# A change to a kernel

A Trainium2 kernel in Tile. Each change is traced through the code before it is run; then its result is given, and at the end why.

## The inputs

From the reference program:

~~~python
D_MODEL = 1024
BATCH = 1
SEQ = 256
DEPTH = 2
GRID_W = 64
CTX_LEN = 256
HEAD_DIM = 64
ROPE_THETA = 10000.0
A_HEADS = 6
A_KV_HEADS = 2
B_CH = 256
CONV_W = 31
C_HEADS = 6
C_KV_HEADS = 2
WINDOW = 128
BLOCK = 128
A_Q = A_HEADS * HEAD_DIM
A_KV = A_KV_HEADS * HEAD_DIM
C_Q = C_HEADS * HEAD_DIM
C_KV = C_KV_HEADS * HEAD_DIM
D_MIX = A_Q + B_CH + C_Q
D_IN = A_Q + 2 * A_KV + 2 * B_CH + C_Q + 2 * C_KV
N_GROUPS = 4
EXPERTS_PER_GROUP = 8
N_EXPERTS = N_GROUPS * EXPERTS_PER_GROUP
TOP_K = 2
D_EXPERT = 512
MOE_CHUNK = 256
N_MOD = 6
EPS = 1e-6
ATTN_SCALE = HEAD_DIM ** -0.5
kernel_name = "hymba_diffusion_hybrid_hmoe"
_drawn_inputs = setup_inputs
def setup_inputs(seed: int = 0) -> dict:
    key = jax.random.key(seed)
    ks = jax.random.split(key, 32)
    f32 = jnp.float32
    def nrm(k, shape, scale):
        return jax.random.normal(k, shape, f32) * scale
    D = D_MODEL
    return {
        "x": nrm(ks[0], (BATCH, SEQ, D), 1.0),
        "c": nrm(ks[1], (BATCH, D), 1.0),
        "ctx": nrm(ks[2], (BATCH, CTX_LEN, D), 1.0),
        "c_ctx": nrm(ks[3], (D,), 1.0),
        "norm1_g": 1.0 + nrm(ks[4], (DEPTH, D), 0.05),
        "norm2_g": 1.0 + nrm(ks[5], (DEPTH, D), 0.05),
        "w_mod": nrm(ks[6], (DEPTH, D, N_MOD * D), 0.5 * D ** -0.5),
        "b_mod": nrm(ks[7], (DEPTH, N_MOD * D), 0.02),
        "w_in": nrm(ks[8], (DEPTH, D, D_IN), D ** -0.5),
        "q_norm_g": 1.0 + nrm(ks[9], (DEPTH, HEAD_DIM), 0.05),
        "k_norm_g": 1.0 + nrm(ks[10], (DEPTH, HEAD_DIM), 0.05),
        "conv_w": nrm(ks[11], (DEPTH, CONV_W, 1, B_CH), CONV_W ** -0.5),
        "conv_b": nrm(ks[12], (DEPTH, B_CH), 0.02),
        "conv_ln_g": 1.0 + nrm(ks[13], (DEPTH, B_CH), 0.05),
        "conv_ln_b": nrm(ks[14], (DEPTH, B_CH), 0.02),
        "sink": nrm(ks[15], (DEPTH, C_HEADS), 0.5),
        "w_out": nrm(ks[16], (DEPTH, D_MIX, D), D_MIX ** -0.5),
        "w_group": nrm(ks[17], (DEPTH, D, N_GROUPS), D ** -0.5),
        "b_group": nrm(ks[18], (DEPTH, N_GROUPS), 0.01),
        "w_expert": nrm(ks[19], (DEPTH, D, N_EXPERTS), D ** -0.5),
        "b_expert": nrm(ks[20], (DEPTH, N_EXPERTS), 0.01),
        "w_gate": nrm(ks[21], (DEPTH, N_EXPERTS, D, D_EXPERT), D ** -0.5),
        "w_up": nrm(ks[22], (DEPTH, N_EXPERTS, D, D_EXPERT), D ** -0.5),
        "w_down": nrm(ks[23], (DEPTH, N_EXPERTS, D_EXPERT, D), D_EXPERT ** -0.5),
        "final_g": 1.0 + nrm(ks[24], (D,), 0.05),
    }
def setup_inputs(seed=0):
    import zlib
    import numpy as np
    out = dict(_drawn_inputs(seed))
    spreads = {}
    factors = {'norm1_g': 4.501,
     'q_norm_g': 8.0,
     'k_norm_g': 8.0,
     'conv_b': 7.155,
     'conv_ln_g': 4.529,
     'conv_ln_b': 8.0,
     'sink': 8.0,
     'b_group': 5.672,
     'b_expert': 5.447}
    for name, (base, spread) in spreads.items():
        noise = np.random.default_rng([zlib.crc32(name.encode()), seed]).standard_normal(out[name].shape)
        drawn = base * np.exp(spread * noise) if base else spread * noise
        out[name] = __import__('jax').numpy.asarray(drawn.astype(out[name].dtype))
    for name, factor in factors.items():
        out[name] = (out[name] * factor).astype(out[name].dtype)
    return out
~~~

## The kernel

This version passes the check below. Parts that the changes do not touch are left out, as marked.

~~~python
from contextlib import ExitStack
import numpy as np
import concourse.bass as bass
import concourse.tile as tile
from concourse import mybir
from concourse.bass import ds
from concourse._compat import with_exitstack
F32 = mybir.dt.float32
F32R = mybir.dt.float32r
BF = mybir.dt.bfloat16
I32 = mybir.dt.int32
AF = mybir.ActivationFunctionType
OP = mybir.AluOpType
AX = mybir.AxisListType
ET = mybir.EngineType
PSUM = bass.MemoryType.PSUM
D = 1024
KC = D // 128
SEQ = 256
DEPTH = 2
HD = 64
NG, EPG, NE = 4, 8, 32
DE = 512
CONV_W = 31
PAD = CONV_W // 2
CAP = 64
EPS = 1e-6
SCALE = HD ** -0.5
NEG = -1.0e30
@with_exitstack
def trunk(ctx: ExitStack, tc: tile.TileContext, t_in, rope, out, cfg):
    nc = tc.nc
    pe, ve, sc, gp, sp = nc.tensor, nc.vector, nc.scalar, nc.gpsimd, nc.sync
    (x_d, c_d, ctx_d, cctx_d, n1_d, n2_d, wmod_d, bmod_d, win_d, qg_d, kg_d, cw_d, cb_d, lg_d, lb_d,
     sink_d, wout_d, wgrp_d, bgrp_d, wexp_d, bexp_d, wgate_d, wup_d, wdown_d, fg_d) = t_in
    ring = ctx.enter_context(tc.tile_pool(name="ring", bufs=1))
    per = ctx.enter_context(tc.tile_pool(name="per", bufs=1))
    sm = ctx.enter_context(tc.tile_pool(name="sm", bufs=2))
    rt = ctx.enter_context(tc.tile_pool(name="rt", bufs=1))
    k4 = ctx.enter_context(tc.tile_pool(name="k4", bufs=cfg["k4"]))
    k2 = {t: ctx.enter_context(tc.tile_pool(name="k2" + t, bufs=n)) for t, n in cfg["k2"].items() if t != "a"}
    ps2 = ctx.enter_context(tc.tile_pool(name="ps2", bufs=2, space=PSUM))
    ps1 = ctx.enter_context(tc.tile_pool(name="ps1", bufs=4, space=PSUM))
    ctx.enter_context(tc.manual_schedule(engines={ET.SP}))
    def K4(name, shape=(128, 1024), dt=F32):
        return k4.tile(list(shape), dt, tag="k4", name=name)
    def K2(name, shape=(128, 512), dt=F32, tag="t"):
        t = k2[tag].tile([shape[0], 256 if tag == "m" else 512], dt, tag="k2" + tag, name=name)
        n = int(np.prod(shape[1:]))
        t = t[:, :n]
        if len(shape) == 3:
            t = t.rearrange("p (a b) -> p a b", a=shape[1])
        elif len(shape) == 4:
            t = t.rearrange("p (a b c) -> p a b c", a=shape[1], b=shape[2])
        return t
    def P2(name, dt=F32):
        return ps2.tile([128, 2, 512], dt, tag="p2", name=name)
    def P1(name, dt=F32):
        return ps1.tile([128, 512], dt, tag="p1", name=name)
    turn = [0]
    def slot(name):
        turn[0] += 1
        return ring.tile([128, 2048], F32, tag=f"ring{turn[0] % cfg['ring']}", name=name)
    def load_k(src, name):
        f = src.shape[1]
        t = slot(name)
        v = t[:, :src.shape[0] // 128 * f].rearrange("p (k f) -> p k f", f=f)
        sp.dma_start(v, src.rearrange("(k p) f -> p k f", p=128))
        return v
    def load_k4(src, name):
        v = K4(name, (128, src.shape[0] // 128, src.shape[1]))
        sp.dma_start(v, src.rearrange("(k p) f -> p k f", p=128))
        return v
    def load_rows(rows, name):
        t = slot(name)
        v = t[:, :rows.shape[1] * rows.shape[2]].rearrange("p (k f) -> p k f", f=rows.shape[2])
        sp.dma_start(v, rows)
        return v
    def load_rows_two(srcs, name):
        vs = [slot(name).rearrange("p (k f) -> p k f", f=512) for _ in srcs]
        for b in range(2):
            for v, src in zip(vs, srcs):
                sp.dma_start(v[:, 2 * b:2 * b + 2], src[b] if isinstance(src, list) else src[:, 2 * b:2 * b + 2])
        return [lambda k, v=v: v[:, k] for v in vs]
    def load_two(srcs, name):
        vs = [slot(name).rearrange("p (k f) -> p k f", f=512) for _ in srcs]
        for b in range(2):
            for v, src in zip(vs, srcs):
                sp.dma_start(v[:, 2 * b:2 * b + 2], src[256 * b:256 * b + 256].rearrange("(k p) f -> p k f", p=128))
        return [lambda k, v=v: v[:, k] for v in vs]
    def load_1024(src, name):
        if src.shape[1] == 512:
            a, b = load_two([src[:512]], name)[0], load_two([src[512:]], name)[0]
            return lambda k: (a if k < 4 else b)(k % 4)
        a = load_k(src[:512], name + "a")
        b = load_k(src[512:], name + "b")
        return lambda k: (a if k < 4 else b)[:, k % 4, :]
    jp = K2("jp", (128, 128), I32)
    gp.iota(jp, pattern=[[1, 128]], base=0, channel_multiplier=-1)
    ident = per.tile([128, 128], F32, name="ident")
    ve.tensor_scalar(ident, jp, 0.0, None, op0=OP.is_equal)
    identr = per.tile([128, 128], F32R, name="identr")
    ve.tensor_copy(identr, ident)
    identb = per.tile([128, 128], BF, name="identb")
    ve.tensor_copy(identb, ident)
    tri = per.tile([128, 128], BF, name="tri")
    ve.tensor_scalar(tri, jp, 0.0, None, op0=OP.is_gt)
    onesb = per.tile([128, 128], BF, name="onesb")
    ve.memset(onesb, 1.0)
    ones = per.tile([128, 1], F32, name="ones")
    ve.memset(ones, 1.0)
    onesc = per.tile([128, 128], F32, name="onesc")
    ve.memset(onesc, 1.0 / 256)
    masks = per.tile([128, 2, 128], BF, name="masks")
# ... lines 115 to 118 left out
    i64 = per.tile([128, 64], F32, name="i64")
    ve.tensor_copy(i64, i64i)
    sli = per.tile([128, 1], I32, name="sli")
    gp.iota(sli[0:64], pattern=[[0, 1]], base=1, channel_multiplier=1)
    gp.iota(sli[64:128], pattern=[[0, 1]], base=1, channel_multiplier=1)
    slotid = per.tile([128, 1], F32, name="slotid")
# ... lines 125 to 128 left out
    i32 = per.tile([128, 2, 32], F32, name="i32")
    ve.tensor_copy(i32, i32i)
    eid, gid = i32[:, 0], i32[:, 1]
    half = per.tile([128, 2], F32, name="half")
# ... lines 133 to 137 left out
    i16 = per.tile([128, 16], F32, name="i16")
    ve.tensor_copy(i16, i16i)
    thr = per.tile([32, 8], F32, name="thr")
    ve.tensor_scalar(thr, i64[:32, :8], float(CAP), None, op0=OP.mult)
    upto = per.tile([32, 32], F32, name="upto")
# ... lines 143 to 147 left out
    for i in range(4):
        t = K4("xtok")
        s = x_d[0] if i < 2 else ctx_d[0]
        (sc if i % 2 else sp).dma_start(t, s[(i % 2) * 128:(i % 2) * 128 + 128, :])
        xtok.append(t)
    vec1 = K2("vec1", (128, 128), tag="w")
    sc.dma_start(vec1[0:16], n1_d.rearrange("l (k p) -> (l k) p", p=128))
# ... lines 155 to 161 left out
    rope_t = per.tile([128, 2, 2, 64], F32, name="rope")
    gqk = per.tile([128, DEPTH, 2, 64], F32, name="gqk")
    rb = per.tile([128, DEPTH, 36], F32, name="rb")
    sinkb = per.tile([128, DEPTH, 6], F32, name="sinkb")
    negsink = per.tile([128, DEPTH, 3, 2], F32, name="negsink")
    def bcast_load(t, src, n, eng=gp):
        eng.dma_start(t, bass.AP(tensor=src.tensor, offset=src.offset, ap=[[0, 128], [1, n]]))
    def small_inputs():
        sp.dma_start(rope_t, rope)
        for l in range(DEPTH):
            bcast_load(gqk[:, l, 0, :], qg_d[l], 64, sp)
            bcast_load(gqk[:, l, 1, :], kg_d[l], 64, sp)
            bcast_load(rb[:, l, 0:4], bgrp_d[l], 4, sp)
            bcast_load(rb[:, l, 4:36], bexp_d[l], 32, sp)
            bcast_load(sinkb[:, l, :], sink_d[l], 6, sp)
        gp.tensor_scalar(negsink, sinkb.rearrange("p l (j h) -> p l j h", h=2), -1.0, None, op0=OP.mult)
    def sqrt_table(after):
        sc.activation(sm.tile([128, 1], F32, name="warm"), after[:, 0:1], AF.Sqrt, scale=0.0)
# ... lines 180 to 184 left out
    scT = per.tile([128, KC, 32], F32, name="scT")
# ... lines 186 to 189 left out
    va = per.tile([128, 128], F32, name="va")
    ve.tensor_copy(va, pv[:, 0:128])
    xT = per.tile([128, KC, 512], F32, name="xT")
    ssq0 = per.tile([128, 4], F32, name="ssq0")
    for i in range(4):
        scr = K4("sqs")
        sc.activation(scr, xtok[i], AF.Square, accum_out=ssq0[:, i:i + 1])
        pt = P2("xt")
        for k in range(KC):
            pe.transpose(pt[:, k // 4, (k % 4) * 128:(k % 4) * 128 + 128], xtok[i][:, 128 * k:128 * k + 128], ident)
        dst = xT[:, :, 128 * i:128 * i + 128]
        src = pt.rearrange("p a (b f) -> p (a b) f", f=128)
        if i % 2:
# ... lines 203 to 205 left out
    vb = per.tile([128, 12], F32, name="vb")
    cw_ = per.tile([128, 124], F32, name="cw")
    cw = cw_.rearrange("p (l t h) -> p l t h", l=DEPTH, h=2)
    def conv_vectors():
        p = P1("pv23")
        pe.transpose(p[:, 0:12], vec3, ident[:12, :12])
        pe.transpose(p[:, 128:252], vec2, ident[:124, :124])
        sc.copy(vb, p[:, 0:12])
        sc.copy(cw_, p[:, 128:252])
    mod = [per.tile([128, 6, KC, 2], F32, name=f"mod{l}") for l in range(DEPTH)]
    amod = [per.tile([128, 2, KC, 2], F32, name=f"amod{l}") for l in range(DEPTH)]
    pick = ident.rearrange("p (q r) -> p q r", r=32)[:, :, 0:2]
    def mod_load(l, m, c0, nc, load=load_k):
# ... lines 219 to 223 left out
        def products(ks=range(KC * nq // 4), two=False, p=None):
            if p is None:
                p = P2("pm").rearrange("p a b -> p (a b)") if two else P1("pm")
                p = p[:, 0:n], p[:, n:n + 16]
            for k in ks:
                for q in range(4):
                    kq = k + q // nq * 4
                    c = q % nq * n
                    pe.matmul(p[0][32 * q:32 * q + 32], scT[:, kq, :], ws[128 * kq // nr][:, kq % (nr // 128), c:c + n],
                              start=k == 0, stop=k == KC * nq // 4 - 1)
            return p
        def compute(two=False, eng=gp, between=None, p=None, made=None):
# ... lines 236 to 254 left out
            if m in (1, 4):
                g = va[:, 16 * (m == 4) + 8 * l + c0:16 * (m == 4) + 8 * l + c0 + nc]
                A = amod[l][:, m // 4, c0:c0 + nc]
# ... lines 258 to 262 left out
    def fill(two=False):
        if todo:
            f = mod_load(*todo.pop(0), 0, 8)
            with tc.high_priority(offset=-cfg["fpri"]):
                f(two)
    def finish_mods(l, m):
        while todo and todo[0] <= (l, m):
            fill()
    def rstd(ssq, n, cnt, name):
        v = sm.tile([128, n], F32, name=name + "v")
        ve.tensor_scalar(v, ssq, 1.0 / cnt, EPS, op0=OP.mult, op1=OP.add)
        s = sm.tile([128, n], F32, name=name + "s")
        sc.activation(s, v, AF.Sqrt)
        r = sm.tile([128, n], F32, name=name + "r")
        ve.reciprocal(r, s)
        u = sm.tile([128, n], F32, name=name + "u")
        ve.tensor_tensor(u, r, r, op=OP.mult)
        ve.scalar_tensor_tensor(u, u, -0.5, v, op0=OP.mult, op1=OP.mult)
        ve.scalar_tensor_tensor(r, u, 1.5, r, op0=OP.add, op1=OP.mult)
        return r
    def row_bcast(p, r, n):
        for i in range(n):
            pe.transpose(p[:, 128 * i:128 * i + 128], r[:, i:i + 1].to_broadcast([128, 128]), ident)
    def modulate(l, r):
# ... lines 287 to 292 left out
        def mul(k):
            if k % 2 == 0:
                hs.append(K4("hT", (128, 2, 512), F32R))
                ls.append(K4("hL", (128, 2, 512), F32R))
            t = ts[k] = K2("hx")
            for s in range(2):
                sl = slice(256 * s, 256 * s + 256)
                ve.scalar_tensor_tensor(t[:, sl], rs[:, sl], amod[l][:, 0, k, s:s + 1], xT[:, k, sl], op0=OP.mult, op1=OP.mult)
        def scale(k):
            t = ts[k]
            for s in range(2):
                sl = slice(256 * s, 256 * s + 256)
                sc.activation(hs[k // 2][:, k % 2, sl], t[:, sl], AF.Identity, bias=mod[l][:, 0, k, s:s + 1])
        def shift(k):
            t = ts.pop(k)
            for s in range(2):
                sl = slice(256 * s, 256 * s + 256)
                ve.scalar_tensor_tensor(ls[k // 2][:, k % 2, sl], t[:, sl], mod[l][:, 0, k, s:s + 1],
                                        hs[k // 2][:, k % 2, sl].bitcast(F32), op0=OP.add, op1=OP.subtract)
        return (mul, scale, shift, lambda k, c0=0, n=512: hs[k // 2][:, k % 2, c0:c0 + n],
                lambda k, c0=0, n=512: ls[k // 2][:, k % 2, c0:c0 + n])
    def split_w(w, n, name, tag="w", eng=None):
        h = K2(name + "h", (128, n), F32R, tag)
        sc.copy(h, w)
        lo = K2(name + "l", (128, n), F32R, tag)
        (eng or cfg_eng("wl")).tensor_tensor(lo, w, h.bitcast(F32), op=OP.subtract)
        return h, lo
    class Splits:
        def __init__(self, w, n, chunks=range(KC), ahead=2, tag="w"):
            self.w, self.n, self.todo, self.made, self.tag = w, n, list(chunks), [], tag
            for _ in range(ahead):
                self.more()
        def more(self):
            if self.todo:
                self.made.append(split_w(self.w(self.todo.pop(0)), self.n, "w", self.tag))
        def next(self):
            self.more()
            return self.made.pop(0)
    def cfg_eng(key):
        pool = cfg.get(key, "v")
        count[key] = count.get(key, -1) + 1
        return {"v": ve, "g": gp}[pool[count[key] % len(pool)]]
    count = {}
    sums, ss1, early = [], [], []
    def square(k, nt):
        q = K2("sq")
        sc.activation(q[:, :nt], xT[:, k, :nt], AF.Square)
        return q
    def sum_tokens(p, part, n_tile, first, last_):
        for i in range(n_tile):
            pe.matmul(p[:, i:i + 1], part[:, 128 * i:128 * i + 128], ones, start=first and i == 0, stop=last_ and i == n_tile - 1)
    def sum_squares(n_tile, name):
        p = P1(name)
        for j, a in enumerate(sums):
            sum_tokens(p, a, n_tile, j == 0, j == len(sums) - 1)
        sums.clear()
        return p[:, :n_tile]
    cosT, sinT = rope_t[:, 0], rope_t[:, 1]
    def rope_mul(dst, src, i, nh):
        t1 = K2("t1", (128, nh, 64))
        t2 = K2("t2", (128, nh, 64))
        ve.tensor_tensor(t1, src, cosT[:, i, None, :].to_broadcast([128, nh, 64]), op=OP.mult)
        s4 = src.rearrange("p h (a b f) -> p b h a f", a=2, b=2)
        d4 = t2.rearrange("p h (a b f) -> p b h a f", a=2, b=2)
        sn = sinT[:, i].rearrange("p (a b f) -> p b a f", a=2, b=2)
        for b in range(2):
            ve.tensor_tensor(d4[:, b], s4[:, 1 - b], sn[:, b, None].to_broadcast([128, nh, 2, 16]), op=OP.mult)
        ve.tensor_tensor(dst, t1, t2, op=OP.add)
    def heads_of(ap):
        return ap.rearrange("p (h d) -> p h d", d=64)
    def head_rstd(views, nh, name):
        n = len(views)
        s = sm.tile([128, n, nh], F32, name=name + "s")
        for i, v in enumerate(views):
            q = K2("sqh", (128, nh, 64))
            sc.activation(q, v, AF.Square)
            ve.tensor_reduce(s[:, i], q, axis=AX.X, op=OP.add)
        return rstd(s.rearrange("p i h -> p (i h)"), n * nh, HD, name).rearrange("p (i h) -> p i h", h=nh)
    trans = ExitStack()
    extra = ExitStack()
    def layer(l):
        last = l == DEPTH - 1
        NT = 2 if last else 4
        N = 128 * NT
        NS = NT // 2
        w = win_d[l]
        wr = rt.tile([128, KC, 64], F32, name="wr")
        gp.memset(wr[:, :, 36:], 0.0)
        def passes(k, wh, wl):
            return ((wh, hH), (wh, hL), (wl, hH))
        wkv, wu = [], []
        def load_kv(j):
            if j % 2 == 0:
                wkv.append(slot("wkv").rearrange("p (k f) -> p k f", f=512))
            rows = w[256 * j:256 * j + 256]
            for c, c_in in ((0, 384), (256, 1536)):
                sp.dma_start(wkv[-1][:, 2 * (j % 2):2 * (j % 2) + 2, c:c + 256],
                             rows[:, c_in:c_in + 256].rearrange("(k p) f -> p k f", p=128))
        def load_u(j):
            wu.append(load_k4(w[256 * j:256 * j + 256, 640:1152], "wU"))
# ... lines 393 to 407 left out
        gpool = conv_pools.enter_context(tc.tile_pool(name=f"gpool{l}", bufs=1))
        k2["a"] = conv_pools.enter_context(tc.tile_pool(name=f"k2a{l}", bufs=cfg["k2"]["a"]))
        gpad = gpool.tile([128, 2, 2, SEQ + 2 * PAD], F32, name="gpad")
# ... lines 411 to 413 left out
        def gate(m, pa, pb):
            sg = K2("sg")
            sc.activation(sg[:, :N], pb, AF.Sigmoid)
            ve.tensor_tensor(gpad[:, m, :NS, PAD:PAD + SEQ], pa.rearrange("p (s t) -> p s t", t=SEQ),
                             sg[:, :N].rearrange("p (s t) -> p s t", t=SEQ), op=OP.mult)
            taps.extend((m, t) for t in range(CONV_W))
        def split_u(k, m):
            src = wU(k).rearrange("p (b a f) -> p a b f", b=2, a=2)[:, m]
            t = K2("wu", (128, 2, 256), F32R, "w")
            h, lo = (t[:, n].rearrange("p (b f) -> p b f", b=2) for n in range(2))
            sc.copy(h, src)
            gp.tensor_tensor(lo, src, h.bitcast(F32), op=OP.subtract)
            return t[:, 0], t[:, 1]
        def product_u(pu, k, parts):
            for b in range(2):
                for n, (ww, hh) in enumerate(passes(k, *parts)):
                    pe.matmul(pu[:, b], ww[:, 128 * b:128 * b + 128], hh(k, 0, N), start=k == 0 and n == 0,
                              stop=k == KC - 1 and n == 2)
# ... lines 432 to 445 left out
        def mul_to(k):
            while muls and muls[0] <= k:
                h_mul(muls.pop(0))
        cf = cfg["fill"][l]
        cv = cfg["cv"][l]
        def product_kv(k, wh, wl, tiles=range(4)):
            for i in tiles:
                for n, (ww, hh) in enumerate(passes(k, wh, wl)):
                    pe.matmul(pk[i], hh(k, 128 * i, 128), ww, start=k == 0 and n == 0, stop=k == KC - 1 and n == 2)
            if l > 0 and k in cf[0]:
                fill(True)
# ... lines 457 to 462 left out
            def modulation(i, work=None):
                first[i](eng=ve, between=work, p=(pm[:, 0, 128 * i:128 * i + 128], pm[:, 1, 16 * i:16 * i + 16]))
            def parts(k):
                h_scale(k)
                h_shift(k)
            def splits(k):
                sk[k] = split_w(wKV(k), 512, "w", eng=ve)
                su[k] = split_u(k, 0)
            def dummies(n):
                for _ in range(n):
                    pe.matmul(pm[:, 1, 256:512], identb, masks.rearrange("p a b -> p (a b)"), start=True, stop=True)
# ... lines 474 to 504 left out
        V = K4("V", (128, 4, 256))
# ... lines 506 to 514 left out
        def tap(m, t):
            a = ca[:, m, :N].rearrange("p (s t) -> p s t", t=SEQ)
            g = gpad[:, m, :NS, t:t + SEQ]
            wt = cw[:, l, t, m:m + 1]
            if t == 0:
                ve.tensor_scalar(a, g, wt, vb[:, 2 * l + m:2 * l + m + 1], op0=OP.mult, op1=OP.add)
            else:
                ve.scalar_tensor_tensor(a, g, wt, a, op0=OP.mult, op1=OP.add)
        def conv(n):
            for m, t in taps[:n]:
                tap(m, t)
            del taps[:n]
        phase = [0]
        def between(k):
            n = phase[0]
            with tc.manual_schedule(engines={ET.DVE}):
                for _ in range(cfg["st"][l][n][k]):
                    if todo_steps:
                        todo_steps.pop(0)()
                conv(cv[n][k])
            if k in cf[1 + n]:
                fill(n == 2)
# ... lines 537 to 553 left out
        def key_rstd():
            r = head_rstd([kn[:, 0:2] for kn in kns], 2, "rk")
            for i in range(4):
                kn = kns[i]
                ve.tensor_tensor(kn[:, 0:2], kn[:, 0:2], r[:, i, :, None].to_broadcast([128, 2, 64]), op=OP.mult)
                gp.tensor_tensor(kn[:, 0:2], kn[:, 0:2], gqk[:, l, 1, None, :].to_broadcast([128, 2, 64]), op=OP.mult)
# ... lines 560 to 579 left out
        def query_rstd():
            r = head_rstd(q0, 6, f"rq{NT}")
            for i in range(NT):
                ve.tensor_tensor(q0[i], q0[i], r[:, i, :, None].to_broadcast([128, 6, 64]), op=OP.mult)
                gp.tensor_tensor(q0[i], q0[i], gqk[:, l, 0, None, :].to_broadcast([128, 6, 64]), op=OP.mult)
# ... lines 585 to 625 left out
        def first_queries():
            pqs.append(project_q(0))
            for i in range(NT):
                qn = K2("qn", (128, 6, 64))
                sc.copy(qn, heads_of(pqs[0][i]))
                q0.append(qn)
            todo_steps.extend([query_rstd] + [lambda i=i: query_tile(0, i, phase[0] == 2) for i in range(NT)])
# ... lines 633 to 640 left out
        def conv_norm():
# ... lines 642 to 655 left out
            for m in range(2):
                ve.tensor_tensor(ca[:, m, :N], ca[:, m, :N], pr[:, :N], op=OP.mult)
                y = K2("cy")
                sc.activation(y[:, :N], ca[:, m, :N], AF.Silu, bias=vb[:, 8 + 2 * l + m:9 + 2 * l + m],
                              scale=vb[:, 4 + 2 * l + m:5 + 2 * l + m])
                sc.copy(cH[:, m, :N], y[:, :N])
                ve.tensor_tensor(cL[:, m, :N], y[:, :N], cH[:, m, :N].bitcast(F32), op=OP.subtract)
            sqrt_table(y)
        cH = K4("cH", (128, 2, 512), F32R)
        cL = K4("cL", (128, 2, 512), F32R)
        def unit(g, j, i):
            nb = 1 if i < 2 else 2
            S = P2("S")
# ... lines 669 to 678 left out
            mx = sm.tile([128, 4], F32, name="mx")[:, :n]
            ve.tensor_reduce(mx, S.rearrange("p h (b k) -> p (h b) k", b=nb), axis=AX.X, op=OP.max)
            nm = sm.tile([128, 4], F32, name="nm")[:, :n]
# ... lines 682 to 687 left out
            P = K4("P", (128, 2, 512))
            lsum = sm.tile([128, 4], F32, name="lsum")[:, :n]
            w_ = 512 // nb
            for h in range(2):
                for b in range(nb):
                    e = h * nb + b
                    sc.activation(P[:, h, w_ * b:w_ * b + w_], S[:, h, w_ * b:w_ * b + w_], AF.Exp,
                                  bias=nm[:, e:e + 1], scale=SCALE, accum_out=lsum[:, e:e + 1])
            if g == 1:
                es = sm.tile([128, 4], F32, name="es")[:, :n]
# ... lines 698 to 701 left out
            rl = sm.tile([128, 4], F32, name="rl")[:, :n]
            ve.reciprocal(rl, lsum)
            def rest():
                PT = K4("PT", (128, 2, 512))
# ... lines 706 to 734 left out
        for g in range(2):
            for j in range(3):
                for i in range(2 if last else 3):
                    ready.append(unit(g, j, i))
                    if n:
                        ready.pop(0)()
                    if later:
                        later.pop(0)()
                    n += 1
                    if n in cf[4]:
                        fill()
        ready.pop()()
        conv_norm()
        conv_pools.close()
        def mixed(c):
            if c in (3, 4):
                return cH[:, c - 3, :N], cL[:, c - 3, :N]
            g, j = c // 5, c % 5
            return qT[g](2 * j, 0, N), qT[g](2 * j + 1, 0, N)
        def chunked(a):
            return a.rearrange("t (a p k) -> t a k p", a=2, k=4)
        def bcast_row(m, s, name, of=lambda a: a):
            t = K4(name)
            p = P2(name)
            for k in range(KC):
                pe.transpose(p[:, k // 4, (k % 4) * 128:(k % 4) * 128 + 128],
                             mod[l][:, m, k, s:s + 1].to_broadcast([128, 128]), ident)
            t_ = t if of is not chunked else t.rearrange("t (a k p) -> t a k p", a=2, k=4)
            sc.copy(t_, of(p.rearrange("p a b -> p (a b)")))
            return t
        def router_bias():
            p = P1("pcb")
            for k in range(KC):
                pe.matmul(p[0:2, :64], mod[l][:, 3, k, :], wr[:, k, :], start=k == 0, stop=k == KC - 1)
            c2 = sm.tile([2, 64], F32, name="c2")
            sc.copy(c2, p[0:2, :64])
            cb = rt.tile([128, 2, 36], F32, name="cb")
            for s in range(NS):
                pe.matmul(p[:, 128 * s + 128:128 * s + 192], ident[0:2, s:s + 1].to_broadcast([2, 128]), c2, start=True, stop=True)
            ve.tensor_tensor(cb[:, :NS], p[:, 128:128 + 128 * NS].rearrange("p (s e) -> p s e", s=NS)[:, :, 0:36],
                             rb[:, l, None, :].to_broadcast([128, NS, 36]), op=OP.add)
            return cb
        uT = []
        finish_mods(l, 4)
        if last:
            finish_mods(l, 5)
        def load_wo():
            src = wout_d[l]
            t = [slot("wo").rearrange("p (c f) -> p c f", f=1024) for _ in range(4)]
            for n in range(4):
                c0, c1 = order[2 * n:2 * n + 2]
                if c1 == c0 + 1:
                    sp.dma_start(t[n], src[128 * c0:128 * c0 + 256].rearrange("(c p) f -> p c f", p=128))
                else:
                    for i, c in enumerate((c0, c1)):
                        sp.dma_start(t[n][:, i], src[128 * c:128 * c + 128])
            at = {c: (i // 2, i % 2) for i, c in enumerate(order)}
            return lambda oh, c: t[at[c][0]][:, at[c][1], 512 * oh:512 * oh + 512]
        order = (0, 1, 2, 5, 6, 7, 3, 4)
        def product(po, o4, c, w):
            mh, ml = mixed(c)
            for n, (ww, mm) in enumerate(((w[0], mh), (w[0], ml), (w[1], mh))):
                pe.matmul(po, ww[:, 128 * o4:128 * o4 + 128], mm, start=c == order[0] and n == 0, stop=c == order[-1] and n == 2)
        NB = NT // 2
        nn = 128 * NB
        U = lambda k, c0, n: uT[k // 2][:, k % 2, c0:c0 + n]
        sq_ = {}
        def residual(o, po):
            for s in range(NS):
                sl = slice(256 * s, 256 * s + 256)
                ve.scalar_tensor_tensor(xT[:, o, sl], po[:, sl], mod[l][:, 2, o, s:s + 1], xT[:, o, sl], op0=OP.mult, op1=OP.add)
            q = sq_[o] = square(o, N)
            if 0 < o < KC - 2:
                gp.tensor_tensor(sq_[0][:, :N], sq_[0][:, :N], q[:, :N], op=OP.add)
            if o % 2 == 0:
                uT.append(K4("uT", (128, 2, 512)))
            for s in range(NS):
                sl = slice(256 * s, 256 * s + 256)
                sc.activation(uT[-1][:, o % 2, sl], xT[:, o, sl], AF.Identity, scale=amod[l][:, 1, o, s:s + 1])
        def logits(k):
            for hf in range(2):
                pe.matmul(pl[64 * hf:64 * hf + 64, :nn], wrA[hf % NS][:, k, :], xT[:, k, nn * hf:nn * hf + nn],
                          start=k == 0, stop=k == KC - 1)
        sp.dma_start(wr[:, :, 0:4], wgrp_d[l].rearrange("(k p) g -> p k g", p=128))
        sp.dma_start(wr[:, :, 4:36], wexp_d[l].rearrange("(k p) g -> p k g", p=128))
        wo = load_wo()
        pp2 = [P2("pwo"), P2("pwo")]
        pre = {}
        def gate_up(m, a, e, pr):
            return (wgate_d, wup_d)[m][l, 2 * pr + e][512 * a:512 * a + 512].rearrange("(p k) f -> p k f", k=4)
        def down(a, e, pr):
            return wdown_d[l, 2 * pr + e][256 * a:256 * a + 256].rearrange("(p k) d -> p k d", k=2)
        def down_half(h, e, pr):
            return [wdown_d[l, 2 * pr + e][256 * a:256 * a + 256, 512 * h:512 * h + 512].rearrange("(p k) d -> p k d", k=2)
                    for a in range(2)]
        keys = [(p, m, a, e) for p in range(2) for m in range(3) for a in range(2) for e in range(2)]
        def weights_of(pr, m, a, e):
            return down(a, e, pr) if m == 2 else gate_up(m, a, e, pr)
        def preload():
            key = keys.pop(0)
            pre[key] = load_rows(weights_of(*key), "wp")
        def preload_k4():
            key = keys.pop(0)
            src = weights_of(*key)
            n = src.shape[1] // 2
            t = []
            for b in range(2):
                v = K4("wp", (128, n, src.shape[2]))
                sp.dma_start(v, src[:, n * b:n * b + n])
                t.append(v)
            pre[key] = t
        if cfg["xs"]:
            key = keys.pop(cfg["xk"])
            src = weights_of(*key)
            xs = extra.enter_context(tc.tile_pool(name=f"xs{l}", bufs=1)).tile([128, *src.shape[1:]], F32, name="xs")
            sp.dma_start(xs, src)
            pre[key] = xs
        late_mod = mod_load(*todo.pop(0), 0, 8) if todo else None
        for _ in range(cfg["ring"]):
            preload()
        def first_half(cs):
            for c in cs:
                w = split_w(wo(0, c), 512, "w")
                for o in range(4):
                    product(pp2[o // 2][:, o % 2, :N], o, c, w)
        first_half(order[:6])
        cb = router_bias()
        po_ = [P1("pwo") for _ in range(4)]
        for i in range(cfg["wo1"]):
            w = split_w(wo(1, order[i]), 512, "w")
            for o in range(4):
                product(po_[o][:, :N], o, order[i], w)
        first_half(order[6:])
        late = {}
        for c in order[cfg["wo1"]:]:
            t = K4("wo2", (128, 2, 512), F32R)
            sc.copy(t[:, 0], wo(1, c))
            ve.tensor_tensor(t[:, 1], wo(1, c), t[:, 0].bitcast(F32), op=OP.subtract)
# ... lines 873 to 876 left out
        for s in range(NS):
            t = K2("wrA", (128, KC, 64))
            gp.tensor_tensor(t, wr, amod[l][:, 1, :, s, None].to_broadcast([128, KC, 64]), op=OP.mult)
            wrA.append(t)
        Brow = []
        for c in order[cfg["wo1"]:4]:
            for o in range(4):
                product(po_[o][:, :N], o, c, late[c])
        for i in range(4):
            residual(i, pp2[i // 2][:, i % 2])
        Brow.append(bcast_row(3, 0, "Brow", chunked))
        pl = P2("pl")[:, 0]
        for o in range(4):
# ... lines 890 to 894 left out
            if o == 0 and NS > 1:
                Brow.append(bcast_row(3, 1, "Brow", chunked))
            if o < 3:
                logits(o)
# ... lines 899 to 912 left out
        def turned(t, ks=range(KC)):
            if t not in ht:
                ht[t] = P2("ht")
            for k in ks:
                pe.transpose(ht[t][:, k // 4, (k % 4) * 128:(k % 4) * 128 + 128], U(k, 128 * t, 128), ident)
        def tokens(t):
            hf[t] = K4("h")
            hH[t] = K4("hH", (128, 1024), F32R)
            p = ht[t].rearrange("p a b -> p (a b)")
            rows = lambda a: a.rearrange("t (a k p) -> t a k p", a=2, k=4)
            for a in range(2):
                ve.scalar_tensor_tensor(rows(hf[t])[:, a], chunked(p)[:, a], r2[:, t:t + 1], rows(Brow[t // 2])[:, a],
                                        op0=OP.mult, op1=OP.add)
            sc.copy(hH[t], hf[t])
        def low(t):
            hL[t] = K4("hL", (128, 1024), F32R)
            ve.tensor_tensor(hL[t], hf[t], hH[t].bitcast(F32), op=OP.subtract)
        turned(0, range(4))
# ... lines 931 to 936 left out
        lg = rt.tile([128, 4, 36], F32, name="lg")[:, :NT]
# ... lines 938 to 942 left out
        def T(name, n):
            i = used.setdefault(name, len(used))
            return tmp[i // 4][:, i % 4, :NT, :n]
        def T1(name):
            return rt.tile([128, 4], F32, name=name)[:, :NT]
        bc = lambda a, n: a[:, :, None].to_broadcast([128, NT, n])
        row = lambda a, n: a[:, None, :].to_broadcast([128, NT, n])
        glog, elog = lg[:, :, 0:4], lg[:, :, 4:36]
        gmx = T1("gmx")
        ve.tensor_reduce(gmx, glog, axis=AX.X, op=OP.max)
        xo = []
        def own_rows():
            for t in range(2):
                xo.append(K4("xo"))
                for a in range(2):
                    p = P1("xot")
                    for k in range(4):
                        pe.transpose(p[:, 128 * k:128 * k + 128], xT[:, 4 * a + k, 128 * t:128 * t + 128], ident)
                    sc.copy(xo[t][:, 512 * a:512 * a + 512], p)
        def first_max(v, mx, ids, n, name):
            q = T("fm", n)
            ve.tensor_tensor(q, v, bc(mx, n), op=OP.is_lt)
            ve.scalar_tensor_tensor(q, q, 64.0, row(ids, n), op0=OP.mult, op1=OP.add)
            ix = T1(name)
            ve.tensor_reduce(ix, q, axis=AX.X, op=OP.min)
            return ix
# ... lines 969 to 971 left out
        el = T("el", 32)
        ve.scalar_tensor_tensor(el, em, NEG, elog, op0=OP.mult, op1=OP.add)
        m1 = T1("m1")
        ve.tensor_reduce(m1, el, axis=AX.X, op=OP.max)
        i1 = first_max(el, m1, eid, 32, "i1")
        s1 = T("s1", 32)
        ve.tensor_tensor(s1, row(eid, 32), bc(i1, 32), op=OP.is_equal)
        if late_mod:
            late_mod()
        if last:
            own_rows()
        if last:
            for i in range(cfg["prex"]):
                key = keys.pop(0)
                src = weights_of(*key)
                v = xT[:, 4 * i:4 * i + 4].rearrange("p k f -> p (k f)").rearrange("p (k f) -> p k f", f=src.shape[2])
                sp.dma_start(v, src)
                pre[key] = v
        el2 = T("el2", 32)
        ve.scalar_tensor_tensor(el2, s1, 2 * NEG, el, op0=OP.mult, op1=OP.add)
        m2 = T1("m2")
        ve.tensor_reduce(m2, el2, axis=AX.X, op=OP.max)
        i2 = first_max(el2, m2, eid, 32, "i2")
        s2 = T("s2", 32)
        ve.tensor_tensor(s2, row(eid, 32), bc(i2, 32), op=OP.is_equal)
        sel = T("sel", 32)
        ve.tensor_tensor(sel, s1, s2, op=OP.add)
        selb = rt.tile([128, 4, 32], BF, name="selb")[:, :NT]
        ve.tensor_copy(selb, sel)
        def keep_warm(n):
            p = P1("warm")
            for _ in range(n):
                pe.matmul(p[:, 0:256], identb, masks.rearrange("p a b -> p (a b)"), start=True, stop=True)
        pp = P1("pp")
        for t in range(NT):
            for u in range(t + 1):
                pe.matmul(pp[:, 32 * t:32 * t + 32], tri if u == t else onesb, selb[:, u, :], start=u == 0, stop=u == t)
# ... lines 1009 to 1011 left out
        pos = rt.tile([128, 4, 32], F32, name="pos")[:, :NT]
        ve.scalar_tensor_tensor(pos, pp[:, :32 * NT].rearrange("p (t e) -> p t e", e=32), 1.0, sel, op0=OP.add, op1=OP.mult)
        def expert_weights():
# ... lines 1015 to 1029 left out
            wt = rt.tile([128, 4, 32], F32, name="wt")[:, :NT]
# ... lines 1031 to 1033 left out
            whl = rt.tile([128, 4, 32, 2], F32R, name="whl")[:, :NT]
# ... lines 1035 to 1042 left out
        def row_adders(YH, YL, oht, new=P1):
            def d_major(o):
                pc = new("pc")
                pe.matmul(pc, YH[:, 128 * o:128 * o + 128], oht, start=True, stop=False)
                pe.matmul(pc, YL[:, 128 * o:128 * o + 128], oht, start=False, stop=True)
                for s in range(2):
                    sl = slice(256 * s, 256 * s + 256)
                    ve.scalar_tensor_tensor(xT[:, o, sl], pc[:, sl], mod[l][:, 5, o, s:s + 1], xT[:, o, sl],
                                            op0=OP.mult, op1=OP.add)
            def t_major(t, hf):
                pc = new("pc")
                o_, sl = oht[:, 128 * t:128 * t + 128], slice(512 * hf, 512 * hf + 512)
                pe.matmul(pc, o_, YH[:, sl], start=True, stop=False)
                pe.matmul(pc, o_, YL[:, sl], start=False, stop=True)
                ve.tensor_tensor(xo[t][:, sl], xo[t][:, sl], pc, op=OP.add)
            if last:
                return [lambda t=t, hf=hf: t_major(t, hf) for hf in range(2) for t in range(2)]
            return [lambda o=o: d_major(o) for o in range(KC)]
        def y_tiles():
            return K4("YH", (128, 1024), F32R), K4("YL", (128, 1024), F32R), K4("Yg") if last else None
        def split_y(py, h, rows, tiles):
            YH, YL, y = tiles
            sl = slice(512 * h, 512 * h + 512)
            py = py[:rows]
            if last:
                ve.tensor_tensor(y[:rows, sl], py, g2r[:rows, sl], op=OP.mult)
                py = y[:rows, sl]
            sc.copy(YH[:rows, sl], py)
            ve.tensor_tensor(YL[:rows, sl], py, YH[:rows, sl].bitcast(F32), op=OP.subtract)
        def quad(qd):
            OH = K4("OH", (128, 4, 4, 64), F32R)
            xg = [K4("xg", (128, KC, 128)) for e in range(2)] if qd else []
            ws = sm.tile([128, 2], F32, name="ws")
            cur = {}
            def onehot():
                n = NT // 2 if qd == 0 else NT
                for t in range(0, NT, n):
                    ve.tensor_tensor(OH[:, t:t + n], pos[:, t:t + n, 4 * qd:4 * qd + 4, None].to_broadcast([128, n, 4, 64]),
                                     i64[:, None, None, :].to_broadcast([128, n, 4, 64]), op=OP.is_equal)
# ... lines 1082 to 1094 left out
            def gather_all(t):
                if t == 0:
                    xg.extend(K4("xg", (128, KC, 128)) for e in range(2))
                    cur["all"] = [P1("pg") for _ in range(KC // 2)]
                rhs = OH[:, t].rearrange("p e s -> p (e s)")
# ... lines 1100 to 1107 left out
            def weights():
                pw = P1("pw")
                for e in range(2):
                    for t in range(NT):
                        pe.matmul(pw[:, 4 * e:4 * e + 4], OH[:, t, 2 * e:2 * e + 2].rearrange("p e s -> p (e s)"),
                                  whl[:, t, 4 * qd + 2 * e:4 * qd + 2 * e + 2].rearrange("p e s -> p (e s)"),
                                  start=t == 0, stop=t == NT - 1)
                w8 = sm.tile([128, 2, 2, 2], F32, name="w8")
                for e in range(2):
                    ve.tensor_tensor(w8[:, e], pw[:, 4 * e:4 * e + 4].rearrange("p (a b) -> p a b", b=2),
                                     half[:, :, None].to_broadcast([128, 2, 2]), op=OP.mult)
                ve.tensor_reduce(ws, w8.rearrange("p e a b -> p e (a b)"), axis=AX.X, op=OP.add)
            return (xg, ws), [onehot, weights] + [lambda k=k: gather(k) for k in range(KC)], gather_all
        def weight(m, a, e, pr):
            t = pre.pop((pr, m, a, e), None) or load_rows(weights_of(pr, m, a, e), "we")
            if not isinstance(t, list):
                return lambda k: t[:, k]
            n = 1 if m == 2 else 2
            return lambda k: t[k // n][:, k % n]
        def pair(pr, xg, ws, burst, final, finish):
            for m in range(2):
# ... lines 1129 to 1153 left out
            def slots():
                pb = P1("pb")
                se = sm.tile([32, 2, 64], F32R, name="se")
                gp.tensor_copy(se, ident[:32, 2 * pr:2 * pr + 2, None].to_broadcast([32, 2, 64]))
                pe.matmul(pb[:, :N], se.rearrange("p a b -> p (a b)"), posT[:, :N], start=True, stop=True)
                ve.tensor_scalar(oht[:, :N], pb[:, :N], slotid, None, op0=OP.is_equal)
            def products(py, wd, fs):
                for f in fs:
                    for e in range(2):
                        pe.matmul(py[64 * e:64 * e + 64, :], actT[:, 128 * f + 64 * e:128 * f + 64 * e + 64],
                                  wd[e](f), start=f == 0, stop=f == 3)
# ... lines 1165 to 1192 left out
        def overflow_count():
            nbl = rt.tile([32, 1], F32, name="nbl")
            full = rt.tile([32, 8], F32, name="full")
            ve.tensor_tensor(full, cnt.to_broadcast([32, 8]), thr, op=OP.is_gt)
            ve.tensor_reduce(nbl, full, axis=AX.X, op=OP.add)
            return nbl
        def overflow(nbl):
            pe_ = P1("pends")
            pe.matmul(pe_[:, :32], nbl.to_broadcast([32, 128]), upto, start=True, stop=True)
            ends = rt.tile([128, 32], F32, name="ends")
# ... lines 1203 to 1206 left out
            tab = rt.tile([128, 17], F32, name="tab")
# ... lines 1208 to 1210 left out
            off = rt.tile([128, 16], F32, name="off")
# ... lines 1212 to 1214 left out
            tabi = rt.tile([128, 17], I32, name="tabi")
# ... lines 1216 to 1230 left out
        def block(i, e, off, sb):
            pc = rt.tile([128, 4], F32, name="bpos")[:, :NT]
            ve.tensor_copy(pc[:, :, None], pos[:, :, ds(e, 1)])
            oc = rt.tile([128, 1], F32, name="boff")
            ve.tensor_copy(oc, off[:, ds(i, 1)])
            ve.tensor_scalar(pc, pc, oc, None, op0=OP.subtract)
            wc = rt.tile([128, 4], F32, name="bw")[:, :NT]
# ... lines 1238 to 1262 left out
            ws = rt.tile([64, 1], F32, name="bws")
# ... lines 1264 to 1287 left out
            YH, YL = sb["y"][:2]
            turn = [0]
            def new(name):
                turn[0] ^= 1
                return sb["p"][turn[0]]
            for f in row_adders(YH[:64], YL[:64], oht[:, :N], new):
                f()
        (cur, (onehot, weights, *_), gather_all), table = quad(0), []
        onehot()
        cnt = rt.tile([32, 1], F32, name="cnt")
        ve.tensor_copy(cnt, pp[:32, 128:129])
        if last:
            g2r = bcast_row(5, 0, "g2r")
        for t in range(1, NT):
# ... lines 1302 to 1306 left out
        low(NT - 1)
        for _ in range(cfg["pre"][l] - 2):
            preload_k4()
        for t in range(NT):
# ... lines 1311 to 1313 left out
        def finish(h, tiles, oht, py):
            YH, YL, Yg = tiles
            if not last:
                adders = row_adders(YH, YL, oht)
                for o in range(4 * h, 4 * h + 4):
# ... lines 1319 to 1324 left out
                if h == 1:
                    f = mod_load(*todo.pop(0), 0, 8)
                    made = f.products(range(2), two=True)
                    p = P1("ss1")
                    for i, o in enumerate((0, 7, 6)):
                        sum_tokens(p, sq_[o], NT, i == 0, i == 2)
                    f.products(range(2, 5), p=made)
                    ss1.append(p[:, :NT])
                    early.extend((f, made))
                return
            if h == 0:
# ... lines 1336 to 1351 left out
            ss = sm.tile([128, 2], F32, name="ssfin")
            ve.tensor_reduce(ss, ssf, axis=AX.X, op=OP.add)
            r = rstd(ss, 2, D, "fin")
            for t in range(2):
                sl = slice(512, 1024)
                ve.scalar_tensor_tensor(scr[t][:, sl], xo[t][:, sl], r[:, t:t + 1], fg[:, sl], op0=OP.mult, op1=OP.mult)
                sc.activation(scr[t][:, 0:512], xo[t][:, 0:512], AF.Identity, scale=r[:, t:t + 1])
                for sl in (slice(0, 512), slice(512, 1024)):
                    sp.dma_start(out[0, 128 * t:128 * t + 128, sl], scr[t][:, sl])
        man = lambda: tc.manual_schedule(engines={ET.PE, ET.DVE, ET.Activation})
        adders = []
        for qd in range(8):
            nxt, steps, _ = quad(qd + 1) if qd < 7 and (qd or cfg["n0"]) else (None, [], None)
            for e in range(2):
                if qd == 0 and e == 1 and not cfg["n0"]:
                    nxt, steps, _ = quad(1)
                if not last and qd == 7 and e == 1:
                    trans.enter_context(tc.manual_schedule(engines={ET.PE, ET.DVE, ET.Activation, ET.Pool}))
                with man():
                    n = 6 if qd else 0
                    mine, steps = (steps[:n], steps[n:]) if e == 0 else (steps, [])
                    hot = 1 if len(mine) > 4 else 0
                    if mine and not last:
                        g = mine[hot:]
                        head, g = (g[:1], g[1:]) if hot else ([], g)
# ... lines 1377 to 1384 left out
                    if qd == 0 and e == 0:
                        at[0].append(lambda: table.append(overflow_count()))
                        at[1].append(lambda: table.append(overflow(table.pop())))
                    def burst(i):
                        for f in at[i]:
                            f()
                    final = qd == 7 and e == 1
                    if final and last:
                        fg = K4("fg")
                        bcast_load(fg, fg_d, D)
                        scr = [K4("fs") for _ in range(2)]
                        ssf = sm.tile([128, 2, 3], F32, name="ssf")
                    adders = pair(2 * qd + e, cur[0][e], cur[1][:, e:e + 1], burst, final, finish)
            cur = nxt
            if qd == 1:
                extra.close()
            if qd == 5:
                overflow_blocks(*table[0])
    for l in range(DEPTH):
        layer(l)
_INS = ["x", "c", "ctx", "c_ctx", "norm1_g", "norm2_g", "w_mod", "b_mod", "w_in", "q_norm_g", "k_norm_g", "conv_w",
        "conv_b", "conv_ln_g", "conv_ln_b", "sink", "w_out", "w_group", "b_group", "w_expert", "b_expert", "w_gate",
        "w_up", "w_down", "final_g"]
_CFG = {"g0": 6, "hv": (3,), "fpri": 1000, "kw": ((12, 6), (6, 4)), "prex": 2, "ff": (3, 2), "n0": 0, "wo1": 2,
        "pre": (3, 4), "ring": 8, "k4": 18, "k2": {"w": 6, "t": 7, "m": 1, "a": 2}, "tls": 1, "ha": (), "xs": 1,
        "xk": 23, "u1": (1, 0),
        "cv": (((0, 0, 0, 0, 0, 0, 0, 0), (2, 2, 2, 2, 2, 2, 2, 2), (2, 2, 2, 2, 2, 2, 2, 2)), ((0, 0, 0, 0, 0, 0, 0, 0), (0, 0, 0, 0, 0, 0, 0, 0), (4, 4, 4, 4, 4, 4, 4, 4))),
        "st": (((0, 0, 0, 0, 1, 0, 0, 0), (1, 0, 1, 0, 1, 0, 1, 0), (0, 2, 0, 1, 1, 1, 1, 0)), ((0, 1, 0, 1, 0, 0, 1, 0), (0, 1, 2, 0, 1, 1, 1, 0), (0, 0, 0, 0, 0, 0, 0, 0))),
        "fill": (((), (7,), (2,), (2, 6), (2,)), ((), (0,), (2, 7), (2,), ())), "wl": "vvvvvg"}
def _rope_table():
    n_freq = HD // 4
    t = np.arange(SEQ)
    inv = (10000.0 ** (-np.arange(n_freq, dtype=np.float32) / n_freq)).astype(np.float32)
    ang = np.stack([(t // 64).astype(np.float32)[:, None] * inv, (t % 64).astype(np.float32)[:, None] * inv], 1)
    cos, sin = np.cos(ang), np.sin(ang)
    tab = np.stack([np.stack([cos, cos], 2), np.stack([-sin, sin], 2)], 0).reshape(2, 2, 128, 64)
    return np.ascontiguousarray(tab.transpose(2, 0, 1, 3)).astype(np.float32)
def build(shapes, cfg=None):
    import concourse.bacc as bacc
    nc = bacc.Bacc("TRN2", target_bir_lowering=False, num_devices=1)
    t_in = [nc.dram_tensor(f"in_{n}_dram", shapes[n], F32, kind="ExternalInput").ap() for n in _INS]
    rope = nc.dram_tensor("in_rope_dram", (128, 2, 2, 64), F32, kind="ExternalInput").ap()
    out = nc.dram_tensor("out_0_dram", (1, SEQ, D), F32, kind="ExternalOutput").ap()
    with tile.TileContext(nc, schedule_with_timeline_sim=bool((cfg or _CFG).get("tls"))) as tc:
        trunk(tc, t_in, rope, out, cfg or _CFG)
    return nc
def kernel(**inputs):
    from concourse.bass_utils import run_bass_kernel_spmd
    arrays = {f"in_{n}_dram": np.ascontiguousarray(inputs[n]) for n in _INS}
    nc = build({n: arrays[f"in_{n}_dram"].shape for n in _INS})
    arrays["in_rope_dram"] = _rope_table()
    r = run_bass_kernel_spmd(nc, [arrays], core_ids=[0])
    return r.results[0]["out_0_dram"]
~~~

## The check

Each version is built for the chip and then run in the instruction-level simulator with its race detector on. The run must end, and the outputs must be finite and agree with the reference within bounds. A version can fail by a data race, a semaphore race, a deadlock, NaN or inf, wrong values, a read of memory that it has not written, or a refusal by the build. The simulator fills memory that was never written with NaN and refuses most reads of bytes that still belong to an earlier tile. Tile gives a tile its slot at its first write; tiles of one tag take their slots in the order in which the code first writes them, while other ready work may be reordered; a deadlock over slots is found when the kernel is built.

## Change 1, to the kernel above

~~~diff
--- before.py
+++ after.py
@@ -797,7 +797,8 @@
                 pe.matmul(po, ww[:, 128 * o4:128 * o4 + 128], mm, start=c == order[0] and n == 0, stop=c == order[-1] and n == 2)
         NB = NT // 2
         nn = 128 * NB
-        U = lambda k, c0, n: uT[k // 2][:, k % 2, c0:c0 + n]
+        uc = 1024 // N
+        U = lambda k, c0, n: uT[k // uc][:, k % uc, c0:c0 + n]
         sq_ = {}
         def residual(o, po):
             for s in range(NS):
@@ -806,11 +807,11 @@
             q = sq_[o] = square(o, N)
             if 0 < o < KC - 2:
                 gp.tensor_tensor(sq_[0][:, :N], sq_[0][:, :N], q[:, :N], op=OP.add)
-            if o % 2 == 0:
-                uT.append(K4("uT", (128, 2, 512)))
+            if o % uc == 0:
+                uT.append(K4("uT", (128, uc, N)))
             for s in range(NS):
                 sl = slice(256 * s, 256 * s + 256)
-                sc.activation(uT[-1][:, o % 2, sl], xT[:, o, sl], AF.Identity, scale=amod[l][:, 1, o, s:s + 1])
+                sc.activation(uT[-1][:, o % uc, sl], xT[:, o, sl], AF.Identity, scale=amod[l][:, 1, o, s:s + 1])
         def logits(k):
             for hf in range(2):
                 pe.matmul(pl[64 * hf:64 * hf + 64, :nn], wrA[hf % NS][:, k, :], xT[:, k, nn * hf:nn * hf + nn],
@@ -1406,7 +1407,7 @@
         "conv_b", "conv_ln_g", "conv_ln_b", "sink", "w_out", "w_group", "b_group", "w_expert", "b_expert", "w_gate",
         "w_up", "w_down", "final_g"]
 _CFG = {"g0": 6, "hv": (3,), "fpri": 1000, "kw": ((12, 6), (6, 4)), "prex": 2, "ff": (3, 2), "n0": 0, "wo1": 2,
-        "pre": (3, 4), "ring": 8, "k4": 18, "k2": {"w": 6, "t": 7, "m": 1, "a": 2}, "tls": 1, "ha": (), "xs": 1,
+        "pre": (3, 5), "ring": 8, "k4": 18, "k2": {"w": 6, "t": 7, "m": 1, "a": 2}, "tls": 1, "ha": (), "xs": 1,
         "xk": 23, "u1": (1, 0),
         "cv": (((0, 0, 0, 0, 0, 0, 0, 0), (2, 2, 2, 2, 2, 2, 2, 2), (2, 2, 2, 2, 2, 2, 2, 2)), ((0, 0, 0, 0, 0, 0, 0, 0), (0, 0, 0, 0, 0, 0, 0, 0), (4, 4, 4, 4, 4, 4, 4, 4))),
         "st": (((0, 0, 0, 0, 1, 0, 0, 0), (1, 0, 1, 0, 1, 0, 1, 0), (0, 2, 0, 1, 1, 1, 1, 0)), ((0, 1, 0, 1, 0, 0, 1, 0), (0, 1, 2, 0, 1, 1, 1, 0), (0, 0, 0, 0, 0, 0, 0, 0))),
~~~

### Trace

1. Hunks in order.
   - `uc = 1024 // N` and `U`: re-index the `uT` tiles (pool `k4`, tag `k4`).
   - `residual`: allocates a `uT` every `uc` chunks with shape `(128, uc, N)` and writes `uT[-1][:, o % uc, sl]`.
   - `_CFG["pre"]`: (3, 4) becomes (3, 5). It feeds `for _ in range(cfg["pre"][l] - 2): preload_k4()`, which touches tag `k4`, `keys`, `pre` and the SP queue.

2. Layer 0: NT = 4, N = 512, uc = 2. The shape is (128, 2, 512), allocated at o = 0, 2, 4, 6, and `U` reads `uT[k // 2][:, k % 2]`. Nothing changes, and `pre[0]` stays 3.

3. Layer 1: NT = 2, N = 256, NS = 1, uc = 4. Allocation happens at o = 0 and o = 4, each 4·256 = 1024 floats, the usual K4 size. At o = 0 the write is `uT[0][:, 0, 0:256]`; at o = 3, `uT[0][:, 3]`; at o = 7, `uT[1][:, 3]`. `U(7, 128, 128)` reads `uT[1][:, 3, 128:256]`, written by the s = 0 activation. Could a read miss its write? Only if residuals ran out of chunk order. The printed calls are `for i in range(4): residual(i, ...)`; the later ones, o = 4 to 7, are partly left out. With ascending order every byte is written under the index that reads it. ScalarE writing an fp32 SBUF slice of 256 columns is legal.

4. Does the smaller `uT` use change the tag's supply? Layer 1 holds two tiles instead of four, until the last `turned` transposes have read them. These transposes feed `tokens`, which precedes `low(NT - 1)`. So the two saved slots matter only up to the transposes; after that, both versions hold no `uT`.

5. What does the extra preload take? `preload_k4` makes two tiles, `for b in range(2): v = K4("wp", ...)`, each 1024 floats. The printed loop now runs three times in layer 1, writing six tiles, against four. The `- 2` suggests two further `preload_k4` calls in a left-out stretch; that is an inference. It fits the name `pre` as the total of such preloads.

6. Which keys are these? `keys` has 24, `xk` 23 removes the last, the ring takes the eight gate and up keys of pair 0, and `prex` takes two. With two earlier K4 preloads, pair 0's four down keys are covered and the loop brings pair 1 gate keys. None of the K4 tiles is read before a `pair` call, and every pair needs the gathered `xg`.

7. Count of tag `k4` (18 slots) in layer 1 once `low(1)` is done and before `gather_all(0)`:
   - `xo`: 2, held until the final output.
   - `hH` and `hL` for two tiles: 4, apparently held for the gathers of later quads (bodies left out).
   - `g2r`: 1, read by `split_y` throughout.
   - `OH` of quad 0: 1.
   - `hf` and `Brow`: released after `low` and `tokens`.
   That is 8. The old preloads, 4 × 2 = 8, give 16, and `xg.extend(K4("xg", ...) for e in range(2))` brings exactly 18. The new count is 8 + 10 = 18 before `xg`, so `xg` would need slots 19 and 20.

8. Does the same count agree with layer 0's constant? `hH` and `hL` hold 8, `OH` 1, `xg` 2, and three preloads 6: 17 of 18. One more preload would give 19. This supports the reading of `pre` as a total.

9. Could a slot come free in time? Tiles of one tag are first written in code order, so all six `wp` tiles precede `xg`. The `wp` tiles are released only after products of pairs 0 and 1; these need activations from `xg`; `xg` waits for a slot. `xo`, `g2r`, `OH` and the `hH`/`hL` tiles wait on later work too. That is a cycle, which Tile reports when the kernel is built.

10. Values and space otherwise: `pre.pop((pr, m, a, e), None)` finds the extra key and `weight` handles the list with n = 2 for gate. Pool bytes are unchanged, as `bufs` is still 18. No fault there.

11. Forecast: the `uT` repacking is sound, but its saving ends before the new `wp` tiles meet `xg`. The likely first failure is a slot deadlock at build in layer 1. The remaining doubt is whether the left-out stretch really holds two K4 preloads; without them the count would be 16 and fit.

Verdict before the run: it deadlocks (chance of passing: 24 in 100).

### Result

The version deadlocked.

~~~text
DeadlockException: Deadlock detected!
Tile se_9404 (needed by I-9405, InstTensorCopy from kernel.py::1158) is waiting for a slot of tag 'se' (without tag= or offset=, a tile's tag is its name) of pool 'sm' (bufs=2); all of that tag's slots are held by se_9086, se_9228.
Tile we_9129 (needed by I-9130, InstDMACopy from kernel.py::77) is waiting for a slot of tag 'ring7' of pool 'ring' (bufs=1); all of that tag's slots are held by wp_8411.
Tile xg_8932 (needed by I-8958, InstTensorCopy from kernel.py::1108) is waiting for a slot of tag 'k4' of pool 'k4' (bufs=18); all of that tag's slots are held by OH_8885, g2r_8891, hH_8879, hH_8903, hL_8907, hL_8918, wp_8805, wp_8807, wp_8809, wp_8811, wp_8920, wp_8922, wp_8924, wp_8926, wp_8928, wp_8930, xo_8833, xo_8846.
Tile ppt_8999 (needed by I-9000, InstMatmult from kernel.py::1040) is waiting for a slot of tag 'p1' of pool 'ps1' (bufs=4); all of that tag's slots are held by pg_8934, pg_8935, pg_8936, pg_8937.
If the tiles on a line above must be live at the same time, raise bufs= for their tag or give some of them another tag.
  line 1435, in kernel: nc = build({n: arrays[f"in_{n}_dram"].shape for n in _INS})
  line 1429, in build: with tile.TileContext(nc, schedule_with_timeline_sim=bool((cfg or _CFG).get("tls"))) as tc:
~~~

## Why change 1 failed

Another version passed the same check. Against the failing version (the hunks that bear on the fault; 2 others are left out):

~~~diff
--- before.py
+++ after.py
@@ -797,8 +799,7 @@
                 pe.matmul(po, ww[:, 128 * o4:128 * o4 + 128], mm, start=c == order[0] and n == 0, stop=c == order[-1] and n == 2)
         NB = NT // 2
         nn = 128 * NB
-        uc = 1024 // N
-        U = lambda k, c0, n: uT[k // uc][:, k % uc, c0:c0 + n]
+        U = lambda k, c0, n: uT[k // 2][:, k % 2, c0:c0 + n]
         sq_ = {}
         def residual(o, po):
             for s in range(NS):
@@ -807,11 +808,11 @@
             q = sq_[o] = square(o, N)
             if 0 < o < KC - 2:
                 gp.tensor_tensor(sq_[0][:, :N], sq_[0][:, :N], q[:, :N], op=OP.add)
-            if o % uc == 0:
-                uT.append(K4("uT", (128, uc, N)))
+            if o % 2 == 0:
+                uT.append(K4("uT", (128, 2, 512)))
             for s in range(NS):
                 sl = slice(256 * s, 256 * s + 256)
-                sc.activation(uT[-1][:, o % uc, sl], xT[:, o, sl], AF.Identity, scale=amod[l][:, 1, o, s:s + 1])
+                sc.activation(uT[-1][:, o % 2, sl], xT[:, o, sl], AF.Identity, scale=amod[l][:, 1, o, s:s + 1])
         def logits(k):
             for hf in range(2):
                 pe.matmul(pl[64 * hf:64 * hf + 64, :nn], wrA[hf % NS][:, k, :], xT[:, k, nn * hf:nn * hf + nn],
@@ -1407,7 +1410,7 @@
         "conv_b", "conv_ln_g", "conv_ln_b", "sink", "w_out", "w_group", "b_group", "w_expert", "b_expert", "w_gate",
         "w_up", "w_down", "final_g"]
 _CFG = {"g0": 6, "hv": (3,), "fpri": 1000, "kw": ((12, 6), (6, 4)), "prex": 2, "ff": (3, 2), "n0": 0, "wo1": 2,
-        "pre": (3, 5), "ring": 8, "k4": 18, "k2": {"w": 6, "t": 7, "m": 1, "a": 2}, "tls": 1, "ha": (), "xs": 1,
+        "pre": (3, 4), "ring": 8, "k4": 18, "k2": {"w": 6, "t": 7, "m": 1, "a": 2}, "tls": 1, "ha": (), "xs": 1,
         "xk": 23, "u1": (1, 0),
         "cv": (((0, 0, 0, 0, 0, 0, 0, 0), (2, 2, 2, 2, 2, 2, 2, 2), (2, 2, 2, 2, 2, 2, 2, 2)), ((0, 0, 0, 0, 0, 0, 0, 0), (0, 0, 0, 0, 0, 0, 0, 0), (4, 4, 4, 4, 4, 4, 4, 4))),
         "st": (((0, 0, 0, 0, 1, 0, 0, 0), (1, 0, 1, 0, 1, 0, 1, 0), (0, 2, 0, 1, 1, 1, 1, 0)), ((0, 1, 0, 1, 0, 0, 1, 0), (0, 1, 2, 0, 1, 1, 1, 0), (0, 0, 0, 0, 0, 0, 0, 0))),
~~~

`"pre": (3, 5)` makes `for _ in range(cfg["pre"][l] - 2): preload_k4()` run three times in layer 1 instead of two. Each call writes two K4 tiles, so six `wp` tiles (wp_8920 to wp_8930) come before the gather instead of four.

The message lists 18 holders of tag `k4`: OH_8885, g2r_8891, two `hH`, two `hL`, two `xo`, four earlier `wp` (wp_8805 to wp_8811) and these six. That is 1 + 1 + 2 + 2 + 2 + 4 + 6 = 18, all of `bufs=18`. xg_8932, made by `xg.extend(K4("xg", ...) for e in range(2))`, then finds no slot.

The `wp` tiles are kept for products of pairs 0 and 1, which need tokens gathered into `xg`. `hH` and `hL` feed the gather and `xo` the final output. So none comes free first. The `pg`, ring and `se` waits are likely downstream of this stop.

No `uT` appears among the holders: the smaller `uT` saved slots that were already free again by then.

The rule, a tag's tiles take slots at first write in code order, comes from the statement of the check; the full tag comes from the message. Returning `"pre"` to (3, 4) leaves 16 holders plus two `xg`, exactly 18. That cures the cycle; restoring the four-tile `uT` is not what removes it.

On a chip. The build stops while the instructions are being ordered, so no program exists and nothing reaches a chip.

The trace in hindsight. The forecast was right. Step 7 decided it: its eight long-lived tiles plus ten `wp` tiles are the message's 18 holders, tile for tile, and `xg` is the waiter it named. Step 9 gives the cycle.

Step 5 rested on an inference about left-out lines, two earlier `preload_k4` calls; wp_8805 to wp_8811 settle it, and with it the doubt in step 11. Step 7's guess that `hH` and `hL` stay held is settled too. Step 4's point that the `uT` saving is over by then agrees with the list of holders. Step 8's layer 0 count, 17 of 18, is not shown by the message; a deeper preload in layer 0 was not run.

To carry over. When a preload count in a shared slot tag is raised on the strength of slots saved elsewhere, count the tiles live at the next first write of that tag, here `xg`, and check that the saved slots were not already free at that point.
